# A change to a kernel

A Trainium2 kernel in raw Bass. Each change is traced through the code before it is run; then its result is given, and at the end why.

## The inputs

From the reference program:

~~~python
D_MODEL = 1024
BATCH = 1
SEQ = 512
DEPTH = 1
HEAD_DIM = 64
D_ATTN = D_MODEL // 2
D_RWKV = D_MODEL - D_ATTN
N_Q_HEADS = D_ATTN // HEAD_DIM
N_KV_HEADS = max(1, N_Q_HEADS // 4)
Q_PER_KV = N_Q_HEADS // N_KV_HEADS
D_KV = N_KV_HEADS * HEAD_DIM
WINDOW = 128
BLOCK = 128
N_BUCKETS = 32
MAX_DISTANCE = 128
N_RWKV_HEADS = D_RWKV // HEAD_DIM
LORA_DECAY = 64
LORA_ICLR = 64
LORA_GATE = 128
RWKV_COLS = 3 * D_RWKV + LORA_DECAY + LORA_ICLR + LORA_GATE
RWKV_SPLITS = (D_RWKV, 2 * D_RWKV, 3 * D_RWKV, 3 * D_RWKV + LORA_DECAY, 3 * D_RWKV + LORA_DECAY + LORA_ICLR)
D_IN = D_ATTN + 2 * D_KV + RWKV_COLS
D_FF = 4 * D_MODEL
CONV_WIDTH = 3
NORM_EPS = 1e-6
GN_EPS = 64e-5
NEG_INF = -1e30
DEPTH_2 = 2
ROT_DIM = HEAD_DIM // 4
ROPE_THETA = 500000.0
Q_BLOCK = 128
EPS = 1e-6
FOX_HEADS = D_MODEL // (2 * HEAD_DIM)
FOX_WIDTH = FOX_HEADS * HEAD_DIM
FOX_FGATE_BIAS = 3.0
DIFF_V_DIM = 2 * HEAD_DIM
DIFF_HEADS = D_MODEL // (2 * DIFF_V_DIM)
DSA_NOPE = HEAD_DIM - ROT_DIM
def setup_inputs(seed=0):
    out = dict(first_inputs(seed))
    for name, value in second_inputs(seed + 1).items():
        if name != "x":
            out[name + "_2"] = value
    return out
def setup_inputs(seed=0):
    import zlib
    import numpy as np
    out = dict(_drawn_inputs(seed))
    spreads = {}
    factors = {'norm_mix_post': 2.691,
     'norm_ffn_pre': 2.943,
     'norm_ffn_post': 3.988,
     'sinks': 4.297,
     'ln_x_g': 3.039,
     'attn_norm_2': 3.798,
     'ffn_norm_2': 4.288,
     'final_norm_2': 2.848,
     'ev_fgate_b_2': 5.496,
     'ev_lambda_q1_2': 3.653,
     'ev_lambda_k1_2': 2.684,
     'ev_subln_2': 7.25,
     'od_kv_norm_2': 8.0,
     'ffn_conv_b_2': 4.213}
    for name, (base, spread) in spreads.items():
        noise = np.random.default_rng([zlib.crc32(name.encode()), seed]).standard_normal(out[name].shape)
        drawn = base * np.exp(spread * noise) if base else spread * noise
        out[name] = __import__('jax').numpy.asarray(drawn.astype(out[name].dtype))
    for name, factor in factors.items():
        out[name] = (out[name] * factor).astype(out[name].dtype)
    return out
~~~

## The kernel

This version passes the check below. Parts that the changes do not touch are left out, as marked.

~~~python
from contextlib import ExitStack, contextmanager
import math
import numpy as np
import concourse.bass as bass
from concourse import mybir
ALU = mybir.AluOpType
ACT = mybir.ActivationFunctionType
AX = mybir.AxisListType
F32 = mybir.dt.float32
F32R = mybir.dt.float32r
P = 128
D = 1024
KD = D // P
S = 512
NT = S // P
HD = 64
NH = 8
C = 64
NCH = S // C
# ... lines 20 to 28 left out
EHALF = math.exp(-0.5)
# ... lines 30 to 90 left out
class Chain:
    def __init__(self, eng, signal, turn=None):
        self.eng, self.s, self.turn = eng, signal, turn
    def __call__(self, ins):
        self.s.by(ins)
        self.eng.wait_ge(self.s.h, self.s.n if self.turn is None else self.turn + self.s.n)
# ... lines 97 to 100 left out
def _program(nc, a, out, whole):
    names = [0]
    def sb(ctx, name, shape, dt=F32, side=None):
        names[0] += 1
        return ctx.enter_context(nc.sbuf_tensor(f"{name}_{names[0]}", shape, dt, side=side))
    here, stale, clear = [], [], []
    def sig(name, kept=False):
        names[0] += 1
        h = clear.pop() if clear and not kept else whole.enter_context(nc.semaphore(f"{name}_{names[0]}"))
        if not kept:
            here.append(h)
        return Signal(h)
# ... lines 113 to 132 left out
    cosT, sinT = sb(whole, "cosT", [P, S]), sb(whole, "sinT", [P, S])
# ... lines 134 to 162 left out
    RAW, CUT, AHEAD = 2, 4, 2
# ... lines 164 to 215 left out
    def load(sp, s):
        if s >= len(plan):
            return
        if s >= RAW:
            sp.wait_ge(w_lo.h, s - RAW + 1)
        for dst, src in plan[s](raw[s % RAW]):
            sp.dma_start(dst, src).then_inc(loaded[s % RAW].h, 16)
# ... lines 223 to 227 left out
    def split_hi(act, s):
        if s >= len(plan):
            return
        act.wait_ge(loaded[s % RAW].h, arrived[s])
        if s >= CUT:
            act.wait_ge(w_used.h, s - CUT + 1)
        n = height[s]
        w_hi.by(act.activation(whi[s % CUT][:, 0:n, :], raw[s % RAW][:, 0:n, :], ACT.Copy))
# ... lines 236 to 251 left out
    def cst_dma(sp, dst, name, signal, rows_=P):
        lo, hi = CST[name]
        sp.dma_start(dst, a["cst"][0:rows_, lo:hi]).then_inc(signal.h, 16)
    class Tables:
# ... lines 256 to 279 left out
        def act(self, act):
            act.wait_ge(self.reduced.h, 1)
            act.activation(self.sinT, self.ang, ACT.Sin).then_inc(self.sined.h, 1)
# ... lines 283 to 338 left out
    class Post:
# ... lines 340 to 356 left out
        def act(self, act):
            for k in range(KD):
                act.wait_ge(self.moved.h, k + 1)
                act.activation(self.hi[:, k, :], xT[:, k, :], ACT.Identity, scale=col(self.scale[0], self.scale[1] + k)).then_inc(self.uppered.h, 1)
# ... lines 361 to 386 left out
    class Cut:
# ... lines 388 to 390 left out
        def act(self, act):
            for k in range(self.n):
                act.activation(self.hi[:, k, :], self.src[:, k, :], ACT.Copy).then_inc(self.uppered.h, 1)
# ... lines 394 to 449 left out
        s0 = state["s"]
# ... lines 451 to 530 left out
    class HeadNorm:
# ... lines 532 to 554 left out
        def upper(self, act, k):
            act.activation(self.hi[:, k, :], self.oT[:, k, :], ACT.Copy).then_inc(self.uppered.h, 1)
        def act(self, act, s0):
# ... lines 558 to 561 left out
            for h in range(5):
                if h < 4:
# ... lines 564 to 566 left out
                    act.activation(x, x, ACT.Exp, scale=-0.5, bias=self.const[:, 1:2]).then_inc(self.rooted.h, 1)
# ... lines 568 to 572 left out
        def lower(self, dve, k):
            dve.wait_ge(self.uppered.h, k + 1)
            dve.tensor_tensor(self.lo[:, k, :], self.oT[:, k, :], self.hi[:, k, :].bitcast(F32), ALU.subtract).then_inc(self.ready.h, 1)
        def dve(self, dve):
            dve.memset(self.const[:, 0:1], EPS).then_inc(self.set.h, 1)
            dve.memset(self.const[:, 1:2], math.log(self.gain)).then_inc(self.set.h, 1)
            for h in range(4):
                dve.tensor_tensor(self.sq[:, h, :], self.oT[:, 4 + h, :], self.oT[:, 4 + h, :], ALU.mult).then_inc(self.squared.h, 1)
# ... lines 581 to 592 left out
    def project_out(oT, scale, mixed=None, make_side=None, gain=None):
        s0, n = state["s"], KD
# ... lines 595 to 597 left out
        with ExitStack() as ctx:
# ... lines 599 to 627 left out
            def _(act):
# ... lines 629 to 632 left out
                for m in range(n):
# ... lines 634 to 638 left out
                    if mixed is None:
                        act.activation(feed["hi"][:, m, :], xT[:, m, :], ACT.Identity, scale=col(scale[0], scale[1] + m)).then_inc(uppered.h, 1)
# ... lines 641 to 664 left out
    def ffn(w_up, ff, w_down, conv, first, pairs, parts, func, add, acc_to, make_lead=None, tail=None):
        hi, lo, rs, acc = feed["hi"], feed["lo"], feed["rs"], feed["acc"]
        with ExitStack() as ctx:
# ... lines 668 to 687 left out
            def hi_in_loop(act, s, i, n, turn_):
                act.wait_ge(loaded[s % RAW].h, i * (turn_ // RAW * 16) + arrived[s])
                act.wait_ge(w_used.h, i * turn_ + (s - CUT + 1))
                act.activation(whi[s % CUT][:, 0:n, :], raw[s % RAW][:, 0:n, :], ACT.Copy).then_inc(w_hi.h, 1)
            def lo_in_loop(pool, s, i, n, turn_):
                pool.wait_ge(w_hi.h, i * turn_ + (s + 1))
                lower(pool, s % RAW, s % CUT, n).then_inc(w_lo.h, 1)
# ... lines 695 to 709 left out
            def _(sp):
                def load_turns(s0, turns, turn_, src):
                    with sp.Fori(1, turns) as i:
                        for j in range(turn_):
                            sp.wait_ge(w_lo.h, i * turn_ + (s0 + j - RAW + 1))
# ... lines 715 to 762 left out
            def _(act):
                def turn(i, hold, last=False, split=True):
                    for j in range(4):
# ... lines 766 to 773 left out
                        act.activation(cb[j][:, :], bank[j][:, :], ACT.Identity,
                                       scale=conv[:, 2, bass.ds(c, 1)], bias=conv[:, 3, bass.ds(c, 1)])\
# ... lines 776 to 796 left out
                def follow(m):
                    act.wait_ge(taken.h, m + 1)
                    if tail[0] == "feed":
                        act.activation(hi[:, m, :], xT[:, m, :], ACT.Identity, scale=col(tail[1], tail[2] + m)).then_inc(uppered.h, 1)
# ... lines 801 to 823 left out
            def _(dve):
# ... lines 825 to 828 left out
                def scale(i, j):
                    dve.wait_ge(w_used.h, i * 4 + (up0 + j + 1))
                    dve.tensor_tensor(bank[j % 4][:, :], bank[j % 4][:, :], rs, ALU.mult).then_inc(scaled.h, 1)
                def turn(i, base, last=False):
# ... lines 833 to 885 left out
    def attend(units, lam=None):
# ... lines 887 to 907 left out
        def wait_weights(eng, u):
            if units[u].paired:
                eng.wait_ge(merged.h, pairs.index(u) + 1)
            else:
                eng.wait_ge(normed.h, whole_.index(u) + 1)
        with ExitStack() as ctx:
# ... lines 914 to 919 left out
            def pool_part(pool):
                for u, x in enumerate(units):
                    e, w = ex[u % 4], x.w
                    if x.sticking:
                        pool.wait_ge(scanned.h, sticks.index(u) + 1)
                        normed.by(pool.tensor_tensor(e[:, :, 0:w - 1], e[:, :, 0:w - 1], rest[u % 2][:, :, 1:w], ALU.mult))
                    elif x.paired:
                        pool.wait_ge(inved.h, softs.index(u) + 1)
# ... lines 928 to 931 left out
                    else:
                        pool.wait_ge(inved.h, softs.index(u) + 1)
# ... lines 934 to 973 left out
            def _(dve):
                chain = Chain(dve, dve_chain)
                for i in range(U + SUM):
# ... lines 977 to 998 left out
                    if 0 <= u < U:
                        x, w = units[u], units[u].w
                        if x.sticking:
                            dve.wait_ge(ready.h, u + 1)
                            if sticks.index(u) >= 2:
                                dve.wait_ge(normed.h, whole_.index(u) - 1)
# ... lines 1005 to 1012 left out
                    if 0 <= u < U and units[u].paired:
                        w, e = units[u].w, ex[u % 4]
                        dve.wait_ge(inved.h, softs.index(u) + 1)
                        dve.wait_ge(halved.h, pairs.index(u) + 1)
# ... lines 1017 to 1019 left out
            def _(act):
                if pairs:
                    act.preload_act_table_set("natural_log_exp_and_others")
                for i in range(U + COPY):
# ... lines 1024 to 1030 left out
                    if i < U:
# ... lines 1032 to 1034 left out
                        if x.sticking:
                            b0, n = 2 * (i % SETS), sticks.index(i)
# ... lines 1037 to 1040 left out
                            act.activation(sm[i % 2][:, :, 0:w], z, ACT.Sigmoid, scale=-HD ** -0.5)
                            ins = act.activation(ex[i % 4][:, :, 0:w], z, ACT.Sigmoid, scale=HD ** -0.5)
                            ready.by(ins)
                        else:
                            act.wait_ge(ready.h, i + 1)
                            for g in range(2):
# ... lines 1047 to 1053 stand in the diff
            def chunks(x):
                return x.rearrange("p (c t) -> p c t", t=C)
            kt, bt, at_ = ep, em, v
            u0, nt = v, oT
            wt = kk[:, :, :].rearrange("p t (c h n) -> p t c h n", c=2, h=4)
            HALF = 4 * HD
            with ExitStack() as c2:
                T, Tt = f[:, 0:4, :], f[:, 4:8, :]
                pm = sb(c2, "pm", [P, NT, S])
                rb = pm
                z, zn = sb(c2, "z", [P, 4, 4, HD]), sb(c2, "zn", [P, 4, HD])
# ... lines 1065 to 1076 stand in the diff
                        order += [(kind, t, l) for t in range(NT)]
                order += [(kind, t, 0) for kind in ("ak", "y", "w", "u") for t in range(NT)]
                where = {x: n for n, x in enumerate(order)}
                BY_ACT = ("turn", "t", "y", "w", "u")
                nth = [sum((x[0] in BY_ACT) == (kind in BY_ACT) for x in order[:n]) for n, (kind, *_) in enumerate(order)]
                def wait_taken(eng, n):
                    eng.wait_ge((copied if order[n][0] in BY_ACT else took).h, nth[n] + 1)
# ... lines 1084 to 1091 left out
                def side(q, hh, c):
                    return slice(q * HALF + hh // 2 * P + c * C, q * HALF + hh // 2 * P + (c + 1) * C)
                def by_parity(q, hh):
                    return slice((hh % 2 * 4 + 2 * q + hh // 2) * C, (hh % 2 * 4 + 2 * q + hh // 2 + 1) * C)
                def of_head(q, hh):
                    return slice((2 * hh + q) * HD, (2 * hh + q + 1) * HD)
                def toks(t, c):
                    return slice(t * P + c * C, t * P + c * C + C)
                def mask(i):
                    return masks[:, i, :].rearrange("p (a b n) -> p a b n", a=1, b=1).broadcast_to([P, 2, 4, C])
                def four(x):
                    return x.rearrange("p (q h n) -> p q h n", q=2, h=4)
# ... lines 1104 to 1112 stand in the diff
                    for c in range(NCH):
                        split_lo(pool, s0 + c + AHEAD)
                block = c2.enter_context(stage(pool_part))
                @block.sync
                def _(sp):
                    cst_dma(sp, masks[:, :, :].rearrange("p l n -> p (l n)"), "packed", s_in)
                    for c in range(NCH):
# ... lines 1120 to 1129 stand in the diff
                            wait_taken(pe, where["p", t, l])
                            if l == 1:
                                wait_taken(pe, where["t", t, 0])
                        elif kind == "t":
                            wait_taken(pe, where["tt", t, l] if l else where["p0", t, 0])
                        elif kind == "y":
                            wait_taken(pe, where["ak", t, 0])
                        elif kind == "u":
                            wait_taken(pe, where["y", t, 0])
                            wait_taken(pe, where["w", t, 0])
                        two = bank[2 * (n % 4)], bank[2 * (n % 4) + 1]
                        if kind == "bonus":
                            for j in range(2):
                                mm = pe.matmul(two[j], pair, cs[:, 2 * t + j, :], start=True, stop=True)
# ... lines 1144 to 1150 stand in the diff
                                    mm = pe.transpose(two[j][:, m * P:(m + 1) * P], src[:, m, b * P:(b + 1) * P], ident)
                        elif kind in ("nt", "p0"):
                            x, y = (aa, kk) if kind == "nt" else (kk, aa)
                            for q, hh, c in MIRRORED:
                                mm = pe.matmul(two[q][part(hh % 2), hh // 2 * P + c * C:hh // 2 * P + (c + 1) * C],
                                               x[part(q), hh, toks(t, c)], y[part(q), hh, toks(t, c)], start=True, stop=True)
                        elif kind == "ak":
                            for q, c, hh in CROSSED:
                                mm = pe.matmul(two[q][part(c), hh * C:(hh + 1) * C], k[part(q), hh, toks(t, c)], kk[part(q), hh, toks(t, c)],
                                               start=True, stop=True)
                        elif kind == "t":
# ... lines 1162 to 1167 left out
                        else:
                            for c, q, hh in CROSSED:
# ... lines 1170 to 1174 left out
                                elif kind == "u":
                                    mm = pe.matmul(o, Tt[part(c), t, at(q, hh)], nt[part(c), t, at(q, hh)], start=True, stop=True)
                                else:
                                    mm = pe.matmul(two[c][part(q), hh * C:(hh + 1) * C], at_[part(c), t, of_head(q, hh)], Tt[part(c), t, at(q, hh)],
# ... lines 1179 to 1185 left out
                            mm = pe.matmul(bank[3], wlo[b][:, i, :], ahi[:, i, :], start=False, stop=i == 3)
                        return mm
# ... lines 1188 to 1194 stand in the diff
                        for hh in range(4):
                            for q in range(2):
# ... lines 1197 to 1201 left out
                        for hh in range(4):
                            for q in range(2):
                                pe.matmul(bank[6 + c][part(q), hh * C:(hh + 1) * C], z[part(q), ch % 4, hh, :], r[part(q), hh, toks(t, c)],
# ... lines 1205 to 1225 left out
                        if c:
                            pe.wait_ge(rtook.h, ch + 1)
                            for n in range(0, len(CROSSED), 2):
                                for j, q, hh in CROSSED[n:n + 2]:
                                    pe.matmul(bank[6 + j][part(q), hh * C:(hh + 1) * C], vt[part(j), t, of_head(q, hh)], rb[part(j), ch % 4, at(q, hh)],
                                              start=False, stop=False, skip_group_check=True)
                                for j, q, hh in CROSSED[n:n + 2]:
                                    mm = pe.matmul(bank[6 + j][part(q), hh * C:(hh + 1) * C], u0[part(j), t, at(q, hh)], rb[part(j), ch % 4 - 1, at(q, hh)],
                                                   start=False, stop=True, skip_group_check=True)
                            mm.then_inc(summed.h, 1)
                @block.vector
# ... lines 1237 to 1246 stand in the diff
                        if kind in BY_ACT:
                            continue
                        dve.wait_ge(made.h, n + 1)
                        acc = both(n % 4)
                        if kind == "bonus":
                            ins = dve.tensor_tensor(cs[:, 2 * t:2 * t + 2, :], banks[:, 2 * (n % 4):2 * (n % 4) + 2, :], v[:, 2 * t:2 * t + 2, :], ALU.mult)
                        elif kind == "nt":
                            ins = dve.tensor_tensor(four(nt[:, t, :]), acc, mask(BEFORE), ALU.mult)
                        elif kind == "p0":
                            chain(dve.tensor_tensor(four(T[:, t, :]), acc, mask(0), ALU.mult))
                            ins = dve.tensor_tensor(four(T[:, t, :]), four(T[:, t, :]), mask(EYE), ALU.add)
                        elif kind == "p":
# ... lines 1259 to 1264 left out
                    for ch in range(NCH):
# ... lines 1266 to 1273 left out
                        if ch < NCH - 1:
                            dve.wait_ge(kv_.h, ch + 1)
                            chain(dve.tensor_tensor(zn[:, :, :], bank[2][:, 0:HALF].rearrange("p (a b) -> p a b", a=4), z[:, ch % 4, :, :], ALU.add))
                            dve.tensor_tensor(z[:, (ch + 1) % 4, :, :], zn[:, :, :],
# ... lines 1278 to 1288 stand in the diff
                        if kind not in BY_ACT:
                            continue
                        act.wait_ge(made.h, n + 1)
                        pr = n % 4
                        if kind == "turn":
# ... lines 1294 to 1303 stand in the diff
                        elif kind == "t":
                            ins = act.activation((T if l else Tt)[:, t, :], bank[2 * pr][:, :], ACT.Copy)
                        else:
                            ins = act.activation(four({"y": nt, "u": u0}[kind][:, t, :]), both(pr), ACT.Copy)
                        ins.then_inc(copied.h, 1)
                    for ch in range(NCH):
                        t, c = ch // 2, ch % 2
                        split_hi(act, s0 + ch + AHEAD)
                        act.wait_ge(w_used.h, s0 + ch + 1)
                        act.activation(f[:, ch, :], bank[3][:, :], ACT.Copy).then_inc(ftaken.h, 1)
                        if c:
                            act.wait_ge(summed.h, t + 1)
                            act.activation(oT[:, :, t * P:(t + 1) * P].rearrange("p a (c j) -> p c a j", c=2), both(3), ACT.Copy).then_inc(otk.h, 1)
                state["s"] += NCH
            with ExitStack() as c5:
# ... lines 1319 to 1328 left out
                def _(pe):
                    for m in range(4):
                        pe.matmul(bank[m][:, :], pair, oT[:, m, :], start=True, stop=True).then_inc(meaned.h, 1)
# ... lines 1332 to 1335 left out
                    for m in range(4):
                        pe.matmul(bank[m][:, :], wgu[:, m * P:(m + 1) * P], zg[:, :], start=True, stop=True).then_inc(gated.h, 1)
                @block.scalar
                def _(act):
# ... lines 1340 to 1345 left out
                    for m in range(4):
                        act.wait_ge(summed.h, m + 1)
                        chain(act.activation(sqd[:, m, :], bank[4 + m][:, :], ACT.Ln, scale=1.0 / HD, bias=eps[:, :]))
                        act.activation(sqd[:, m, :], sqd[:, m, :], ACT.Exp, scale=-0.5).then_inc(rooted.h, 1)
                @block.vector
                def _(dve):
                    chain = Chain(dve, dve_chain)
                    dve.memset(eps[:, :], GN_EPS).then_inc(set_.h, 1)
                    for m in range(4):
                        dve.wait_ge(meaned.h, m + 1)
                        dve.scalar_tensor_tensor(dd[:, m, :], bank[m][:, :], -1.0 / HD, oT[:, m, :], ALU.mult, ALU.add).then_inc(centred.h, 1)
# ... lines 1357 to 1362 left out
    class TableSide(Side):
# ... lines 1364 to 1387 left out
        def dve_after(self, dve, chain, m):
# ... lines 1389 to 1393 left out
                    dve.tensor_copy(conv2[l][:, :, :].rearrange("p t n -> p (t n)"), bank[7][:, l * 4 * n2:(l + 1) * 4 * n2])
            if m == self.ANGLES:
# ... lines 1396 to 1402 stand in the diff
        with ExitStack() as ctx:
            xin = oT.rearrange("p k s -> p (k s)").rearrange("p (t d) -> p t d", t=NT)
            shifted = r[:, :, :].rearrange("p a b -> p (a b)").rearrange("p (h x) -> p h x", h=NH)
            prow, sq = sb(ctx, "prow", [P, P]), sb(ctx, "sq", [P, 2, S])
# ... lines 1407 to 1413 stand in the diff
            pt = [sb(ctx, f"pt{i}", [P, 2, 2 * P]) for i in range(2)]
            mx = [sb(ctx, f"mx{i}", [P, 3, 2]) for i in range(2)]
            rstd = Rstd(ctx, 1, D, EPS, 3)
# ... lines 1417 to 1424 stand in the diff
            s_gain, gained, columned = sig("s_gain"), sig("gained"), sig("columned")
            s_x = [sig("s_x0"), sig("s_x1")]
            s_cst, s_q, s_t, s_f, s_row = (sig(x) for x in ("s_cst", "s_q", "s_t", "s_f", "s_row"))
            rowed, copied, packed, turned, taken, uppered, ready, squared, summed = (
                sig(x) for x in ("rowed", "copied", "packed", "turned", "taken", "uppered", "ready", "squared", "summed"))
            known, flipped_b, biased, scaled, tapped, moved = (
                sig(x) for x in ("known", "flipped_b", "biased", "scaled", "tapped", "moved"))
            vturned, vtaken, scored, masked, exped, normed, flipped, ptaken, weighed, otaken = (
                sig(x) for x in ("vturned", "vtaken", "scored", "masked", "exped", "normed", "flipped", "ptaken", "weighed", "otaken"))
            def dst(m):
# ... lines 1435 to 1442 left out
                return (r, k, v)[i // 4][:, i % 4, :] if i < 12 else (zt, zg)[i - 12][:, :]
# ... lines 1444 to 1446 left out
            at_q = [ORDER1.index(("q", p)) for p in range(PAIRS)]
            at_v = ORDER1.index("V")
# ... lines 1449 to 1452 left out
            FIRST = 3
# ... lines 1454 to 1460 stand in the diff
            def key_of(m, at):
                return m - at if at <= m < at + 4 else None
# ... lines 1463 to 1470 left out
            def pool_part(pool):
# ... lines 1472 to 1484 left out
                for m in range(LEAD + 1, n + AHEAD):
                    split_lo(pool, s0 + m)
                    i = m - 18
# ... lines 1488 to 1495 stand in the diff
                x = a["x"][0].rearrange("(t p) d -> p t d", p=P)
                sp.dma_start(cst[:, :], a["cst"][:, 0:3 * P]).then_inc(s_cst.h, 16)
                for q in range(2):
                    sp.dma_start(xin[:, :, q * 4 * P:(q + 1) * 4 * P], x[:, :, q * 4 * P:(q + 1) * 4 * P]).then_inc(s_x[q].h, 16)
# ... lines 1500 to 1508 stand in the diff
                    load(sp, s0 + m)
                    if m == RAW + 2:
# ... lines 1511 to 1631 left out
            def _(act):
# ... lines 1633 to 1641 left out
                        act.wait_ge(summed.h, kk - 2)
                    act.activation(sq[:, kk % 2, :] if kk else acc, xT[:, kk, :], ACT.Square).then_inc(squared.h, 1)
# ... lines 1644 to 1651 stand in the diff
                square(KD - 1)
                act.preload_act_table_set("sqrt_and_others")
                split_hi(act, s0 + 3)
                rstd.act(act)
                for q in range(4):
                    act.wait_ge(flipped_b.h, q + 1)
                    biased.by(act.activation(bias[:, 2 * q:2 * q + 2, :].rearrange("p h x -> p (h x)"), bank[4 + q][:, :], ACT.Copy))
# ... lines 1659 to 1661 left out
                def root(i):
                    act.wait_ge(bounded.h, i + 1)
                    chain(act.activation(roots[i % 2][:, :], roots[i % 2][:, :], ACT.Ln))
                    act.activation(roots[i % 2][:, :], roots[i % 2][:, :], ACT.Exp, scale=-0.5).then_inc(rooted.h, 1)
                for m in range(n):
# ... lines 1667 to 1671 left out
                    for u in starting(m):
# ... lines 1673 to 1677 left out
                        for g in range(2):
                            ins = act.activation(ex[u % 2][:, g, c0:2 * P + 1], sm[u % 2][:, g, c0:2 * P + 1], ACT.Exp, bias=mx[u % 2][:, 0, g:g + 1],
                                                 scale=-1.0, accum_out=mx[u % 2][:, 1, g:g + 1])
# ... lines 1681 to 1694 left out
                    if m == AT_Z + 1:
                        act.wait_ge(moved.h, AT_Z + 1)
                        act.activation(zt[0:HD, :], zt[0:HD, :], ACT.Tanh).then_inc(tanhed.h, 1)
                    if m == AT_Z + 2:
                        act.wait_ge(moved.h, AT_Z + 2)
                        act.activation(zg[:, :], zg[:, :], ACT.Tanh, scale=0.5).then_inc(zgated.h, 1)
                    if m - 1 in AT_K:
                        i = AT_K.index(m - 1)
                        act.wait_ge(moved.h, m)
                        act.activation(unit_k[:, i, :], k[:, i, :], ACT.Identity, scale=col("k_k", i)).then_inc(keyed.h, 1)
                    i, h = low_rank(m)
                    if i is not None:
# ... lines 1707 to 1709 left out
                        act.activation(aa[:, i, :] if h else rated[:, :], bank[3][:, :], ACT.Tanh, scale=0.5,
                                       bias=halved[:, 4 * h + i:4 * h + i + 1]).then_inc(ratesof.h, 1)
                    i = key_of(m, KSQUARE)
                    if i is not None:
                        act.wait_ge(keyed.h, i + 1)
# ... lines 1715 to 1718 left out
                        act.activation(sq[:, i % 2, :], unit_k[:, i, :], ACT.Square).then_inc(ksquared.h, 1)
                    if m == RANK + 8:
                        act.preload_act_table_set("natural_log_exp_and_others")
# ... lines 1722 to 1734 stand in the diff
                dve.wait_ge(gained.h, 1)
                dve.tensor_copy(pcol[:, 0:KD], bank[2][:, 0:KD]).then_inc(taken.h, 1)
# ... lines 1737 to 1759 left out
                def unit_key(i):
                    dve.wait_ge(rooted.h, i + 1)
                    chain(dve.scalar_tensor_tensor(unit_k[:, i, :], unit_k[:, i, :], -1.0, roots[i % 2][:, :], ALU.mult, ALU.mult))
                    chain(dve.scalar_tensor_tensor(aa[:, i, :], aa[:, i, :], -1.0, unit_k[:, i, :], ALU.mult, ALU.mult))
                for m in range(n):
# ... lines 1765 to 1795 left out
                    if MIX <= m < MIX + 8 and (m - MIX) % 2 == 0:
# ... lines 1797 to 1801 left out
                        scanned.by(dve.tensor_tensor_scan(decay[:, i, :], inside[:, :], rated[:, :], 0.0, ALU.mult, ALU.add))
                        chain(dve.tensor_scalar(aa[:, i, :], aa[:, i, :], 0.5, 0.5, ALU.mult, ALU.add))
                        chain(dve.tensor_scalar(mixin[:, :], aa[:, i, :], -1.0, col("k_a", i), ALU.add, ALU.mult))
                        dve.wait_ge(keyed.h, i + 1)
                        chain(dve.scalar_tensor_tensor(k[:, i, :], mixin[:, :], 1.0, k[:, i, :], ALU.add, ALU.mult))
                    if m == AT_Z + 4:
                        dve.wait_ge(zgated.h, 1)
                        chain(dve.tensor_scalar(zg[:, :], zg[:, :], 0.5, 0.5, ALU.mult, ALU.add))
                    if m in BONUS:
                        i = BONUS.index(m)
                        dve.wait_ge(moved.h, AT_R[i] + 1)
                        dve.scalar_tensor_tensor(cs[:, i, :], r[:, i, :], col("r_k", i), k[:, i, :], ALU.mult, ALU.mult).then_inc(bonused.h, 1)
                    i = key_of(m, KSUM)
# ... lines 1815 to 1829 stand in the diff
        def __init__(self, ctx, af, av, bv, rotated, vta, vtb, forget, mask, lam, lam_init, cosT, sinT):
            self.af, self.av, self.bv, self.rotated, self.vta, self.vtb = af, av, bv, rotated, vta, vtb
            self.forget, self.mask, self.lam, self.lam_init = forget, mask, lam, lam_init
            self.rot = Rotate(ctx, cosT, sinT)
# ... lines 1834 to 1838 left out
            self.got, self.made, self.did, self.summed, self.exped, self.filled, self.emptied = (
                sig(n) for n in ("got", "made", "did", "summed", "exped", "filled", "emptied"))
# ... lines 1841 to 1846 left out
        def act(self, act, m):
            if m == self.OPENS:
                chain = Chain(act, act_chain)
                act.wait_ge(self.summed.h, 1)
                act.activation(self.sm[:, :], self.sm[:, :], ACT.Exp).then_inc(self.exped.h, 1)
# ... lines 1852 to 1948 left out
    class Indexer(Side):
# ... lines 1950 to 1986 left out
        def pe(self, pe, free, m):
            if m == 1:
                pe.wait_ge(self.clipped.h, len(self.order))
# ... lines 1990 to 2002 left out
        def dve(self, dve, chain, free):
# ... lines 2004 to 2017 left out
            dve.wait_ge(self.added.h, len(self.order))
# ... lines 2019 to 2054 left out
    def odd_mixer(cosT, sinT, oT):
        with ExitStack() as ctx:
            sq_, sk_, sv_ = (sb(ctx, n, [P, 4, S]) for n in ("sq", "sk", "sv"))
            own = sb(ctx, "own", [P, P])
            with ExitStack() as ds:
# ... lines 2060 to 2076 left out
                dk, dv, vt = sb(ds, "dk", [P, 4, S]), sb(ds, "dv", [P, NT, 4, P]), sb(ds, "vt", [P, NT, 4, P])
                with ExitStack() as c1:
                    made, keyed, flipped = sig("made"), sig("keyed"), sig("flipped")
                    block = c1.enter_context(stage())
                    @block.tensor
                    def _(pe):
# ... lines 2083 to 2088 left out
                        for t in range(NT):
                            pe.wait_ge(keyed.h, t + 1)
# ... lines 2091 to 2094 left out
                    def _(dve):
                        for m in range(4):
                            dve.wait_ge(made.h, m + 1)
                            dve.tensor_copy(dk[:, m, :], bank[m][:, :]).then_inc(keyed.h, 1)
                        dve.wait_ge(keyed.h, 4)
# ... lines 2100 to 2123 left out
    def final():
        with ExitStack() as ctx:
# ... lines 2126 to 2141 left out
            def _(act):
                rs_.act(act)
                act.wait_ge(rs_.inverted.h, 1)
                for n in range(0, 2 * NT, 2):
                    act.wait_ge(turned.h, n + 1)
                    act.activation(res[:, n // NT, n % NT, :], bank[n][:, :], ACT.Identity, scale=rs_.st[:, 2, n % NT:n % NT + 1]).then_inc(copied[0].h, 1)
# ... lines 2148 to 2163 left out
    def layer_one():
        open_feed()
        with ExitStack() as st:
            oT = sb(st, "oT", [P, KD, S])
            with ExitStack() as rw:
# ... lines 2169 to 2180 stand in the diff
    def layers():
        f = layer_one()
# ... lines 2183 to 2186 left out
        for layer in range(2):
            with ExitStack() as at:
                oT = sb(at, "oT", [P, KD, S])
                gain = even_mixer(cosT, sinT, oT, f) if layer == 0 else odd_mixer(cosT, sinT, oT)
# ... lines 2191 to 2216 left out
~~~

## The check

Each version is built for the chip and then run in the instruction-level simulator with its race detector on. The run must end, and the outputs must be finite and agree with the reference within bounds. A version can fail by a data race, a semaphore race, a deadlock, NaN or inf, wrong values, a read of memory that it has not written, or a refusal by the build. The simulator fills memory that was never written with NaN and refuses most reads of bytes that still belong to an earlier tile.

## Change 1, to the kernel above

~~~diff
--- before.py
+++ after.py
@@ -1047,7 +1047,7 @@
                                 ins = act.activation(ex[i % 4][:, g, 0:w], sm[i % 2][:, g, 0:w], ACT.Exp, bias=mx[i % 4][:, 0, g:g + 1], scale=-1.0,
                                                      accum_out=mx[i % 4][:, 1, g:g + 1])
                             exped.by(ins)
-    def rwkv(r, k, v, zg, aa, kk, decay, cs, pc, oT, attended, f):
+    def rwkv(r, k, v, zg, aa, kk, cs, pc, grow, shrink, oT, attended, f):
         with ExitStack() as ctx:
             ep, em, vt = (sb(ctx, n, [P, 4, S]) for n in ("ep", "em", "vt"))
             masks = sb(ctx, "masks", [P, 10, C])
@@ -1065,12 +1065,12 @@
                 ahi, alo = (sb(c2, n, [P, 4, S], F32R, "right") for n in ("ahi", "alo"))
                 s0 = state["s"]
                 made, took, copied, uppered, lowered = (sig(n) for n in ("made", "took", "copied", "uppered", "lowered"))
-                s_in, expd, keyed = sig("s_in"), sig("expd"), sig("keyed")
+                s_in, keyed = sig("s_in"), sig("keyed")
                 read, u_done, kv_, z_done, produced, rtook, summed, otk, ftaken, decayed = (
                     sig(n) for n in ("read", "u_done", "kv", "z_done", "produced", "rtook", "summed", "otk", "ftaken", "decayed"))
                 order = [(kind, t, 0) for kind in ("nt", "p0") for t in range(NT)]
-                order += [("turn", 0, 0), ("turn", 1, 0), ("bonus", 0, 0), ("bonus", 1, 0), ("turn", 6, 0), ("turn", 7, 0)]
-                order += [("t", t, 0) for t in range(NT)]
+                order = [("bonus", 0, 0), ("bonus", 1, 0)] + order[:4] + [("turn", 0, 0), ("turn", 1, 0)] + order[4:]
+                order += [("turn", 6, 0), ("turn", 7, 0)] + [("t", t, 0) for t in range(NT)]
                 order += [("turn", x, 0) for x in (4, 5, 2, 3)]
                 for l in range(1, LEVELS):
                     for kind in ("p", "tt", "t") if l < LEVELS - 1 else ("p", "tt"):
@@ -1104,9 +1104,10 @@
                 def both(pr):
                     return banks[:, 2 * pr:2 * pr + 2, 0:HALF].rearrange("p q (h n) -> p q h n", h=4)
                 def pool_part(pool):
-                    pool.wait_ge(expd.h, 4)
-                    pool.tensor_tensor(k[:, 2:4, :], k[:, 2:4, :], em[:, 2:4, :], ALU.mult).then_inc(decayed.h, 1)
-                    pool.tensor_tensor(r[:, 2:4, :], r[:, 2:4, :], ep[:, 2:4, :], ALU.mult).then_inc(decayed.h, 1)
+                    for x, by in ((k, grow), (r, shrink)):
+                        for i in (2, 3):
+                            pool.tensor_tensor(x[:, i, :], x[:, i, :], by[i % 2][:, :], ALU.mult).then_inc(decayed.h, 1)
+                    wait_taken(pool, where["t", 0, 0])
                     for kk_ in range(4):
                         pool.wait_ge(uppered.h, kk_ + 1)
                         pool.tensor_tensor(alo[:, kk_, :], attended[:, kk_, :], ahi[:, kk_, :].bitcast(F32), ALU.subtract).then_inc(lowered.h, 1)
@@ -1120,10 +1121,11 @@
                         load(sp, s0 + LOADED + c)
                 @block.tensor
                 def _(pe):
-                    pe.wait_ge(keyed.h, 2)
                     for n, (kind, t, l) in enumerate(order):
                         if n >= 4:
                             wait_taken(pe, n - 4)
+                        if n == where["nt", 0, 0]:
+                            pe.wait_ge(keyed.h, 2)
                         if kind == "p":
                             wait_taken(pe, where["p0" if l == 1 else "t", t, l - 1])
                         elif kind == "tt":
@@ -1144,7 +1146,7 @@
                         elif kind == "turn":
                             src = (v, k, aa, kk)[t // 2]
                             if t == 2:
-                                pe.wait_ge(decayed.h, 1)
+                                pe.wait_ge(decayed.h, 2)
                             for j in range(2):
                                 b = t % 2 * 2 + j
                                 for m in range(4):
@@ -1188,7 +1190,7 @@
                     for n in range(len(order) - 4, len(order)):
                         wait_taken(pe, n)
                     pe.wait_ge(lowered.h, 4)
-                    pe.wait_ge(decayed.h, 2)
+                    pe.wait_ge(decayed.h, 4)
                     for ch in range(NCH):
                         t, c = ch // 2, ch % 2
                         pe.wait_ge(z_done.h, ch + 1)
@@ -1237,10 +1239,9 @@
                 def _(dve):
                     chain = Chain(dve, dve_chain)
                     for i in (2, 3):
-                        dve.wait_ge(expd.h, 2 * i - 2)
                         later = chunks(kk[:, i, :])[:, :, 1:C]
-                        dve.tensor_tensor(later, later, chunks(ep[:, i, :])[:, :, 0:C - 1], ALU.mult)
-                        dve.tensor_tensor(aa[:, i, :], aa[:, i, :], em[:, i, :], ALU.mult).then_inc(keyed.h, 1)
+                        dve.tensor_tensor(later, later, chunks(shrink[i % 2][:, :])[:, :, 0:C - 1], ALU.mult)
+                        dve.tensor_tensor(aa[:, i, :], aa[:, i, :], grow[i % 2][:, :], ALU.mult).then_inc(keyed.h, 1)
                     dve.memset(z[:, 0, :, :], 0.0).then_inc(z_done.h, 1)
                     dve.wait_ge(s_in.h, 16)
                     for n, (kind, t, l) in enumerate(order):
@@ -1278,11 +1279,6 @@
                                               pc[:, :, ch:ch + 1].broadcast_to([P, 4, HD]), ALU.mult).then_inc(z_done.h, 1)
                 @block.scalar
                 def _(act):
-                    for i in (2, 3):
-                        act.activation(ep[:, i, :], decay[:, i, :], ACT.Exp, scale=-EHALF).then_inc(expd.h, 1)
-                        act.activation(em[:, i, :], decay[:, i, :], ACT.Exp, scale=EHALF).then_inc(expd.h, 1)
-                    act.wait_ge(expd.h, 3)
-                    act.activation(pc[:, 2:4, :], ep[:, 2:4, :].rearrange("p i (c t) -> p i c t", t=C)[:, :, :, C - 1], ACT.Copy).then_inc(expd.h, 1)
                     for kk_ in range(4):
                         act.activation(ahi[:, kk_, :], attended[:, kk_, :], ACT.Copy).then_inc(uppered.h, 1)
                     for n, (kind, t, l) in enumerate(order):
@@ -1294,10 +1290,6 @@
                             b = t % 2 * 2
                             if t == 6:
                                 wait_taken(act, where["bonus", 1, 0])
-                            elif t == 4:
-                                act.wait_ge(decayed.h, 1)
-                            elif t == 2:
-                                act.wait_ge(decayed.h, 2)
                             ins = act.activation((vt, kt, bt, at_)[t // 2][:, b:b + 2, :], banks[:, 2 * pr:2 * pr + 2, :], ACT.Copy)
                         elif kind == "w":
                             ins = act.activation(wt[:, t, :, :, :], both(pr), ACT.Copy)
@@ -1396,7 +1388,7 @@
                 self.tables.dve(dve, chain)
             if m == self.ANGLES + 3:
                 self.tables.last_dve(dve, chain)
-    def first_stage(oT, r, k, v, zt, zg, aa, unit_k, decay, cs, pc):
+    def first_stage(oT, r, k, v, zt, zg, aa, unit_k, decay, cs, pc, vT, grow, shrink):
         s0, n, LEAD = state["s"], len(ORDER1), 2
         UNITS, PAIRS, TURNS = 4 * NT, 4, 3
         hi, lo, rs, acc = feed["hi"], feed["lo"], feed["rs"], feed["acc"]
@@ -1407,7 +1399,7 @@
             table, hot, row = sb(ctx, "table", [BUCKETS + 1, NH]), sb(ctx, "hot", [BUCKETS + 1, RLEN]), sb(ctx, "row", [NH, RLEN])
             flip, bias = sb(ctx, "flip", [P, P]), sb(ctx, "bias", [P, NH, 2 * P])
             sinks, nsinks, keepmix = sb(ctx, "sinks", [P, NH]), sb(ctx, "nsinks", [P, NH]), sb(ctx, "keepmix", [P, 14])
-            kd, vT, vt = sb(ctx, "kd", [P, S]), sb(ctx, "vT", [P, S]), sb(ctx, "vt", [P, NT, P])
+            kd, vt = sb(ctx, "kd", [P, S]), sb(ctx, "vt", [P, NT, P])
             qT = cs
             sm = [sb(ctx, f"sm{i}", [P, 2, 2 * P + 1]) for i in range(2)]
             ex = [sb(ctx, f"ex{i}", [P, 2, 2 * P + 1]) for i in range(2)]
@@ -1417,8 +1409,7 @@
             lora, inside, rated = cosT, sinT, vT
             halved, mixin, roots = sb(ctx, "halved", [P, 8]), sb(ctx, "mixin", [P, S]), sb(ctx, "roots", [P, S])
             roots = [roots, mixin]
-            ep, em = (cosT, vT), (sinT, zt)
-            zgated, bonused, expd = sig("zgated"), sig("bonused"), sig("expd")
+            zgated, bonused, expd, pooled, decayed = (sig(x) for x in ("zgated", "bonused", "expd", "pooled", "decayed"))
             s_l, tanhed, ranked, ratesof, scanned, keyed, ksquared, ksummed, bounded, rooted = (
                 sig(x) for x in ("s_l", "tanhed", "ranked", "rates", "scanned", "keyed", "ksquared", "ksummed", "bounded", "rooted"))
             s_p = sig("s_p", True)
@@ -1454,7 +1445,7 @@
             AT_Z = ORDER1.index(("p", 12))
             AT_K = [ORDER1.index(("p", 4 + i)) for i in range(4)]
             RANK, MIX, KSQUARE, KSUM = 6, 8, 13, 14
-            BONUS, EXPS = (13, 14, 16, 18), 15
+            BONUS, EXPS, UNITE = (13, 14, 16, 18), (15, 16, 18, 19), KSUM + 2
             AT_R = [ORDER1.index(("p", i)) for i in range(4)]
             def low_rank(m):
                 return divmod(m - RANK, 2) if RANK <= m < RANK + 8 else (None, None)
@@ -1488,8 +1479,8 @@
                     if i in (0, 1):
                         pool.wait_ge(expd.h, 2 * i + 2)
                         pool.wait_ge(bonused.h, i + 1)
-                        pool.tensor_tensor(k[:, i, :], k[:, i, :], em[i][:, :], ALU.mult)
-                        pool.tensor_tensor(r[:, i, :], r[:, i, :], ep[i][:, :], ALU.mult)
+                        pool.tensor_tensor(k[:, i, :], k[:, i, :], grow[i][:, :], ALU.mult)
+                        pool.tensor_tensor(r[:, i, :], r[:, i, :], shrink[i][:, :], ALU.mult).then_inc(pooled.h, 1)
             block = ctx.enter_context(stage(pool_part))
             @block.sync
             def _(sp):
@@ -1500,9 +1491,9 @@
                     load(sp, s0 + q)
                 cst_dma(sp, flip[:, :], "flip", s_f)
                 sp.dma_start(sinks[:, :], a["sinks"][0:1, :].broadcast_to([P, NH])).then_inc(s_f.h, 16)
+                load(sp, s0 + RAW)
                 sp.wait_ge(copied.h, 1)
                 sp.dma_start(scratch[:, :], row[:, :]).then_inc(s_row.h, 16)
-                load(sp, s0 + RAW)
                 sp.wait_ge(s_row.h, 16)
                 sp.dma_start(shifted, bass.AP(tensor=scratch.tensor, offset=0, ap=[[1, P], [RLEN, NH], [1, 2 * P]])).then_inc(s_row.h, 16)
                 for m in range(RAW + 1, n + LOADED):
@@ -1644,8 +1635,8 @@
                 for kk in range(KD):
                     act.wait_ge(taken.h, kk + 2)
                     act.activation(hi[:, kk, :], xT[:, kk, :], ACT.Identity, scale=col("norm_mix_pre", kk)).then_inc(uppered.h, 1)
-                    if kk in (0, 3, 6):
-                        split_hi(act, s0 + kk // 3)
+                    if kk in (0, 2, 6):
+                        split_hi(act, s0 + (kk + 1) // 3)
                     if kk >= 2:
                         square(kk - 2)
                 square(KD - 2)
@@ -1722,13 +1713,16 @@
                     i = key_of(m, KSUM + 1)
                     if i is not None:
                         root(i)
-                    i = m - EXPS
-                    if i in (0, 1):
+                    if m in EXPS:
+                        i = EXPS.index(m)
                         act.wait_ge(scanned.h, 4)
-                        act.activation(ep[i][:, :], decay[:, i, :], ACT.Exp, scale=-EHALF).then_inc(expd.h, 1)
-                        act.activation(em[i][:, :], decay[:, i, :], ACT.Exp, scale=EHALF).then_inc(expd.h, 1)
+                        if i >= 2:
+                            act.wait_ge(pooled.h, i - 1)
+                            act.wait_ge(decayed.h, i - 1)
+                        act.activation(shrink[i % 2][:, :], decay[:, i, :], ACT.Exp, scale=-EHALF).then_inc(expd.h, 1)
+                        act.activation(grow[i % 2][:, :], decay[:, i, :], ACT.Exp, scale=EHALF).then_inc(expd.h, 1)
                         act.wait_ge(expd.h, 2 * i + 1)
-                        act.activation(pc[:, i, :], ep[i][:, :].rearrange("p (c t) -> p c t", t=C)[:, :, C - 1], ACT.Copy)
+                        act.activation(pc[:, i, :], shrink[i % 2][:, :].rearrange("p (c t) -> p c t", t=C)[:, :, C - 1], ACT.Copy)
             @block.vector
             def _(dve):
                 chain = Chain(dve, dve_chain)
@@ -1815,15 +1809,15 @@
                     if i is not None:
                         dve.wait_ge(ksummed.h, i + 1)
                         bounded.by(dve.tensor_scalar(roots[i % 2][:, :], bank[3][:, :], 1e-24, None, ALU.max))
-                    i = key_of(m, KSUM + 1)
+                    i = key_of(m, UNITE)
                     if i is not None:
                         unit_key(i)
-                    i = m - EXPS - 1
+                    i = m - UNITE - 1
                     if i in (0, 1):
                         dve.wait_ge(expd.h, 2 * i + 2)
                         later = unit_k[:, i, :].rearrange("p (c t) -> p c t", t=C)[:, :, 1:C]
-                        chain(dve.tensor_tensor(later, later, ep[i][:, :].rearrange("p (c t) -> p c t", t=C)[:, :, 0:C - 1], ALU.mult))
-                        chain(dve.tensor_tensor(aa[:, i, :], aa[:, i, :], em[i][:, :], ALU.mult))
+                        chain(dve.tensor_tensor(later, later, shrink[i][:, :].rearrange("p (c t) -> p c t", t=C)[:, :, 0:C - 1], ALU.mult))
+                        dve.tensor_tensor(aa[:, i, :], aa[:, i, :], grow[i][:, :], ALU.mult).then_inc(decayed.h, 1)
         state["s"] += n
     class EvenSide(Side):
         OPENS, PICKS, TURNS_A, TURNS_B = 6, 7, 11, 17
@@ -2169,12 +2163,13 @@
                 r, k, v = (sb(rw, n, [P, 4, S]) for n in "rkv")
                 zt, zg = sb(rw, "zt", [P, S]), sb(rw, "zg", [P, S])
                 aa, kk = sb(rw, "aa", [P, 4, S]), sb(rw, "kk", [P, 4, S])
-                cs, pc = sb(rw, "cs", [P, 4, S]), sb(rw, "pc", [P, 4, NCH])
+                cs, pc, vT = sb(rw, "cs", [P, 4, S]), sb(rw, "pc", [P, 4, NCH]), sb(rw, "vT", [P, S])
                 decay = oT[:, 4:8, :]
-                first_stage(oT, r, k, v, zt, zg, aa, kk, decay, cs, pc)
+                grow, shrink = (sinT, zt), (cosT, vT)
+                first_stage(oT, r, k, v, zt, zg, aa, kk, decay, cs, pc, vT, grow, shrink)
                 close_feed()
                 f = sb(held, "f", [P, KD, S], F32, "right")
-                rwkv(r, k, v, zg, aa, kk, decay, cs, pc, oT[:, 4:8, :], oT[:, 0:4, :], f)
+                rwkv(r, k, v, zg, aa, kk, cs, pc, grow, shrink, oT[:, 4:8, :], oT[:, 0:4, :], f)
             open_feed()
             project_out(oT, None, f, TableSide)
         return f
~~~

### Trace

1. Hunks, in order.
 - `rwkv` signature: `decay` goes; `grow`, `shrink` come in.
 - `expd` is dropped. `order` puts the bonus first and "turn" 0, 1 between nt and p0 (bank pairs n % 4).
 - Pool: four products per `by[i % 2]`, `decayed` to 4, then a wait on "t", 0.
 - PE: `keyed` wait moved to the first nt; `decayed` waits become 2 and 4.
 - DVE: reads `shrink`, `grow`, no `expd` wait.
 - ACT: the Exps and the pc copy go, and so do the turn 4 and turn 2 waits.
 - `first_stage`: `vT` from outside; `pooled`, `decayed` new; `EXPS` a tuple, `UNITE = KSUM + 2`.
 - Pool increments `pooled`; SP loads slab RAW earlier; ACT split times 0, 2, 6.
 - ACT makes four exponentials in two pairs of buffers; DVE runs `unit_key` at `UNITE`, the decay products one later.
 - `layer_one`: `vT` in `rw`, `grow = (sinT, zt)`, `shrink = (cosT, vT)`.

2. The new `order`: n=0,1 bonus; 2-5 nt; 6,7 turn 0,1; 8-11 p0; 12,13 turn 6,7; 14-17 t; 18-21 turn 4,5,2,3. Can a bank pair be reused too early? `wait_taken(pe, n - 4)` follows the new list, and `nth` is computed from it. At n=9 nt 3 (n=5) is taken; n=14 waits explicitly for p0, 0. Turn 6 overwrites `v` and waits for bonus 1, n=1. Closed. Bonus reads neither `aa` nor `kk`, so it does not need `keyed`; nt, which reads both, still waits for 2.

3. `decayed` in rwkv: Pool order is k2, k3, r2, r3. PE turn 2 waits for 2, so k2 and k3 are complete; the chunk loop waits for 4, so r is complete. The removed ACT waits guarded `em` and `ep` against Pool's reads; Pool no longer reads them, and turns 4 and 2 are now their first writers. `nt` lies over the old `decay` (oT 4:8), whose reads now end in the first stage. Closed.

4. Can Pool's wait for "t", 0 close a cycle? It asks `copied >= 5` (turn 0, 1, 6, 7, then t 0). ACT does its four `ahi` copies without Pool. PE up to n=14 needs nothing from Pool, and turn 2's `decayed` 2 is issued before the wait. No cycle.

5. Space. `vT` now lives through rwkv, 2048 bytes. With it in the shared base, rwkv adds f 16384, ep/em/vt 24576, masks 2560, pm 8192, z and zn 5120, ahi/alo 16384: 73216. The first stage adds hi, lo, rs, acc (36864 if [P, KD, S] twice and [P, S] twice) plus roughly 38 KB of its own tiles. That peak did not grow and is the larger by these figures. No refusal shows, though the feed's shapes are left out.

6. SP: `load(sp, s0 + RAW)` now precedes the wait for `copied` 1. It waits for `w_lo` of slab s0. ACT issues `split_hi` for it at kk=0. Pool's first lines are left out, so whether that split waits on the row DMA cannot be read. ACT splits (0+1)//3=0, 3//3=1, 7//3=2: the same three slabs.

7. Exponentials: i = 0..3 at m = 15, 16, 18, 19. For i=2, `shrink[0]` and `grow[0]` are overwritten. Readers: Pool's k and r products; the r product carries `pooled`. The Trainium skill's GPSIMD page says each core starts instruction N+1 after its share of N, so completion of the second on all cores covers the first. DVE's `later` product is chained, then the aa product increments `decayed`. ACT waits `pooled` 1 and `decayed` 1. ACT's own pc copy from m=15 precedes the chained Ln at m=16, and ACT is a strict FIFO. For i=3 the counts are 2 and 2. Closed. DVE's aa product at m=17 needs `expd` 2, made at ACT m=15: no cycle.

8. `UNITE`: `unit_key(i)` moved from m=15+i to m=16+i. Its operand is `roots[i % 2]`, two buffers. Writers: `bounded.by(dve.tensor_scalar(roots[i % 2][:, :], bank[3][:, :], ...))` at `key_of(m, KSUM)`, m=14+i; then ACT `root(i)` at m=15+i. Is a buffer still unread when the next bound lands? In the DVE body the KSUM block stands before the UNITE block.
 - m=14: bound(0) into roots[0].
 - m=15: bound(1) into roots[1].
 - m=16: bound(2) into roots[0], then unit_key(0) reads roots[0].
 - m=17: bound(3) into roots[1], then unit_key(1) reads roots[1].
 Before the change, unit_key(0) ran at m=15, ahead of bound(2). Now the inverse root of head pair 0 is gone before its only reader.

9. Does anything order the accesses across engines? bound(2) waits only `ksummed >= 3`. The square behind it is issued by ACT at m=15 in the KSQUARE block, ahead of `root(0)` in that same trip, so this chain does not cover `root(0)`. The `rooted >= 1` wait, which used to stand before bound(2), now follows it inside `unit_key(0)`. By the printed waits alone, DVE's write of roots[0] could therefore meet ACT's Ln and Exp there. On the other side, bound(2) raises `bounded` to 3, which is all that `root(2)` waits for in `root`; by the printed waits alone, its Ln and Exp could write roots[0] while unit_key(0), waiting only for `rooted` 1, reads it. Neither pair has a printed wait between its two sides. Nor is there a printed wait for roots[1] with 1 and 3.

10. Could left-out waits order them? Some DVE and ACT lines of the loop are left out, and a bank handshake might order one pair. Even then unit_key(0) would read pair 2's bound, rooted or not, and give wrong unit keys, because the DVE program order of step 8 is fixed. unit_key(2) at m=18 and unit_key(3) at m=19 read their own buffers, since no bound follows.

11. Weighing. The exponentials, the new order, Pool's wait and the buffer handover hold. The fault is `UNITE = KSUM + 2` with two `roots` buffers: on every schedule the wrong contents are read, and the pairs of step 9 have no printed wait between them. The race detector should meet the unordered accesses before the outputs are compared, so a data race is the forecast, with wrong values behind it.

Verdict before the run: it fails with a data race (chance of passing: 4 in 100).

### Result

The version failed with a data race.

~~~text
RaceCondition: Single-core race (core 0)
READ(roots_69) without proper synchronization with prior op WRITE(roots_69) which is DVE instruction #200, but this READ is only synchronized with DVE instructions through #196.
Prior Instruction I-1698 : DVE TensorScalarPtr wait:S[ksummed_82]>=3 out=[dt.float32@roots_69_set:[[512, 128], [1, 512]]] in=[dt.float32@banks_set+1536:[[4096, 128], [1, 512]], 0.000000000000000000000001] op0=AluOpType.max reverse0=False op1=AluOpType.bypass reverse1=False apply_transpose=False is_tensor_scalar_addr=False is_scalar_tensor_tensor=False is_tensor_tensor_scan=False negate_second_output=False  update:S[bounded_83]++1
Current Instruction I-1700 : DVE TensorScalarPtr wait:S[rooted_84]>=1 out=[dt.float32@kk_37_set:[[2048, 128], [1, 512]]] in=[dt.float32@kk_37_set:[[2048, 128], [1, 512]], -1, dt.float32@roots_69_set:[[512, 128], [1, 512]]] op0=AluOpType.mult reverse0=False op1=AluOpType.mult reverse1=False apply_transpose=False is_tensor_scalar_addr=False is_scalar_tensor_tensor=True is_tensor_tensor_scan=False negate_second_output=False  update:S[dve_chain_25]++1
~~~

## Trying a fix

Step 8 of the trace found this fault. I-1698, which waits for `ksummed` 3, is bound(2), DVE #200, writing roots[0]. I-1700, which waits for `rooted` 1, is `unit_key(0)` reading it, synchronized only through #196. The reader has to stand before the bound.

~~~diff
--- before.py
+++ after.py
@@ -1806,11 +1806,11 @@
                         dve.wait_ge(moved.h, AT_R[i] + 1)
                         dve.scalar_tensor_tensor(cs[:, i, :], r[:, i, :], col("r_k", i), k[:, i, :], ALU.mult, ALU.mult).then_inc(bonused.h, 1)
+                    i = key_of(m, UNITE)
+                    if i is not None:
+                        unit_key(i)
                     i = key_of(m, KSUM)
                     if i is not None:
                         dve.wait_ge(ksummed.h, i + 1)
                         bounded.by(dve.tensor_scalar(roots[i % 2][:, :], bank[3][:, :], 1e-24, None, ALU.max))
-                    i = key_of(m, UNITE)
-                    if i is not None:
-                        unit_key(i)
                     i = m - UNITE - 1
                     if i in (0, 1):
~~~

At m=16 `unit_key(0)` waits for `rooted` 1, reads roots[0] and is chained before bound(2) overwrites it; m=17 does the same for roots[1]. `root(0)` at m=15 needs only bound(0), so no cycle appears. `UNITE`, the counts and the space stay as they were. The remaining risk is a fault in the new exponentials or in `rwkv` that this race hid. Chance of passing: 85 in 100.

The patched version passed the check.

The run confirms that the reordered trip passes with `UNITE = KSUM + 2` kept; the patched version was not run on a chip. It cures the fault: `unit_key(0)` and `unit_key(1)` finish with their buffers before bound(2) and bound(3) refill them. Those two bounds now stand behind the `rooted` waits for 1 and 2, as they did before the change. Setting `UNITE` back to `KSUM + 1` would also put each reader before the next bound of its buffer, but it would take back the later trip (not run).

## Why change 1 failed

The rule is that a later writer of a rotating buffer must follow its last reader. Moving `unit_key` one trip later used up the whole distance that two `roots` buffers give, so the order inside the trip decides. Before the change, `unit_key(0)` ran at m=15 and waited there for `rooted` 1 and for its own `chain`, ahead of bound(2) at m=16.

A chip would be harmed too (not run): program order puts pair 2's bound in roots[0] before pair 0's inverse root is used.

The trace in hindsight. Step 8 decided it with the trips m=14 to 17. The pair in the message is neither of the two that step 9 names: bound(2) and `unit_key(0)` are both on DVE, and between them stands only the wait for `rooted` 1, which does not wait for bound(2) to complete. Step 1 counts loosely at "ACT makes four exponentials": `shrink` and `grow` are each made for four i, so there are eight `ACT.Exp` activations. Other counts hold on recount: `copied` >= 5 in step 4, 73216 bytes in step 5, trips 15, 16, 18, 19 in step 7. Step 5's first-stage figure assumed feed shapes, and step 6 left Pool's first lines open; the patched version's pass settles both doubts for the check. Step 9's second fault, DVE against ACT on `roots`, is not named by the message and is none: in the left-out lines DVE's wait for `tapped` and ACT's wait for `scaled` order those pairs, before the patch as after it.

To carry over. When a consumer in a software-pipelined loop is moved one trip later, recount producer-to-consumer distance against the number of rotating buffers; where they are equal, check that the consumer stands before the producer's next write in the same trip and is ordered before it.
